# PSUM layout and transpose pipelining in the attention stage: bank-sized transpose pieces over three buffers, and a compact output accumulator

A Trainium2 kernel in raw Bass, reviewed for correctness before it was run.

## The reference

~~~python
import math
import jax, jax.numpy as jnp
from jax import lax
import numpy as np
D_MODEL = 1024
BATCH = 1
SEQ = 1024
DEPTH = 1
CHUNK = 64
D_MIX = D_MODEL
RWKV_HEADS = 8
RWKV_HEAD_DIM = 64
RWKV_WIDTH = RWKV_HEADS * RWKV_HEAD_DIM
DECAY_RANK = 64
A_RANK = 64
GATE_RANK = 128
GN_EPS = 64e-5
ATTN_HEADS = 8
ATTN_HEAD_DIM = 64
ATTN_WIDTH = ATTN_HEADS * ATTN_HEAD_DIM
IDX_HEADS = 8
IDX_DIM = 64
MAX_TOPK = 256
Q_BLOCK = 64
REL_BUCKETS = 32
REL_MAX_DISTANCE = 128
D_FF = 4 * D_MODEL
PLE_DIM = 256
NORM_EPS = 1e-6
LN_EPS = 1e-6
NEG_INF = -1e30
RWKV_SPLITS = (RWKV_WIDTH, DECAY_RANK, RWKV_WIDTH, RWKV_WIDTH, A_RANK, GATE_RANK)
RWKV_COLS = sum(RWKV_SPLITS)
DSA_SPLITS = (ATTN_WIDTH, ATTN_WIDTH, ATTN_WIDTH, IDX_HEADS * IDX_DIM, IDX_DIM, IDX_HEADS)
DSA_COLS = sum(DSA_SPLITS)
IN_COLS = RWKV_COLS + DSA_COLS
kernel_name = 'hybrid_rwkv7_dsa_stream_block'
def _split(z, sizes):
    idx, acc = [], 0
    for s in sizes[:-1]:
        acc += s
        idx.append(acc)
    return jnp.split(z, idx, axis=-1)
def rms_norm(x, g):
    xf = x.astype(jnp.float32)
    y = xf * lax.rsqrt(jnp.mean(xf * xf, axis=-1, keepdims=True) + NORM_EPS) * g.astype(jnp.float32)
    return y.astype(x.dtype)
def t5_bucket(rel):
    half = REL_BUCKETS // 2
    max_exact = half // 2
    ret = jnp.where(rel > 0, half, 0)
    n = jnp.abs(rel)
    nf = jnp.maximum(n, 1).astype(jnp.float32)
    large = max_exact + (jnp.log(nf / max_exact) / math.log(REL_MAX_DISTANCE / max_exact)
                         * (half - max_exact)).astype(jnp.int32)
    large = jnp.minimum(large, half - 1)
    return ret + jnp.where(n < max_exact, n, large)
def rwkv7_time_mix(z, mu, w0, w2, a0, a2, g2, k_k, k_a, r_k, ln_g, ln_b):
    B, S, _ = z.shape
    H, N = RWKV_HEADS, RWKV_HEAD_DIM
    f32 = jnp.float32
    z = z.astype(f32)
    z_prev = jnp.pad(z, ((0, 0), (1, 0), (0, 0)))[:, :-1]
    z = z + (z_prev - z) * mu.astype(f32)
    r, zw, k, v, za, zg = _split(z, RWKV_SPLITS)
    w_log = -jax.nn.softplus(-(w0.astype(f32) + jnp.tanh(zw) @ w2.astype(f32))) - 0.5
    decay = jnp.exp(-jnp.exp(w_log))
    a = jax.nn.sigmoid(a0.astype(f32) + za @ a2.astype(f32))
    g = jax.nn.sigmoid(zg) @ g2.astype(f32)
    hs = lambda t: t.reshape(B, S, H, N)
    r, decay, k, v, a = hs(r), hs(decay), hs(k), hs(v), hs(a)
    kk = k * k_k.astype(f32).reshape(H, N)
    kk = kk / jnp.maximum(jnp.sqrt(jnp.sum(kk * kk, axis=-1, keepdims=True)), 1e-12)
    k = k * (1.0 + (a - 1.0) * k_a.astype(f32).reshape(H, N))
    def step(state, inp):
        r_t, w_t, k_t, v_t, kk_t, a_t = inp
        sa = jnp.einsum('bhvk,bhk->bhv', state, -kk_t)
        state = (state * w_t[:, :, None, :]
                 + sa[..., :, None] * (kk_t * a_t)[..., None, :]
                 + v_t[..., :, None] * k_t[..., None, :])
        return state, jnp.einsum('bhvk,bhk->bhv', state, r_t)
    seq_first = lambda t: jnp.swapaxes(t, 0, 1)
    state0 = jnp.zeros((B, H, N, N), f32)
    _, o = lax.scan(step, state0, (seq_first(r), seq_first(decay), seq_first(k),
                                   seq_first(v), seq_first(kk), seq_first(a)))
    o = seq_first(o)
    mean = jnp.mean(o, axis=-1, keepdims=True)
    var = jnp.mean(jnp.square(o - mean), axis=-1, keepdims=True)
    o = (o - mean) * lax.rsqrt(var + GN_EPS) * ln_g.astype(f32).reshape(H, N) + ln_b.astype(f32).reshape(H, N)
    o = o + jnp.sum(r * k * r_k.astype(f32), axis=-1, keepdims=True) * v
    return o.reshape(B, S, RWKV_WIDTH) * g
def dsa_attention(z, k_ln_g, k_ln_b, rel_bias):
    B, S, _ = z.shape
    f32 = jnp.float32
    q, k, v, qi, ki, wi = _split(z, DSA_SPLITS)
    q = q.reshape(B, S, ATTN_HEADS, ATTN_HEAD_DIM)
    k = k.reshape(B, S, ATTN_HEADS, ATTN_HEAD_DIM)
    v = v.reshape(B, S, ATTN_HEADS, ATTN_HEAD_DIM)
    qi = qi.reshape(B, S, IDX_HEADS, IDX_DIM).astype(f32)
    kf = ki.astype(f32)
    k_mean = jnp.mean(kf, axis=-1, keepdims=True)
    k_var = jnp.mean(jnp.square(kf - k_mean), axis=-1, keepdims=True)
    ki = (kf - k_mean) * lax.rsqrt(k_var + LN_EPS) * k_ln_g.astype(f32) + k_ln_b.astype(f32)
    wi = wi.astype(f32) * IDX_HEADS ** -0.5
    topk = min(MAX_TOPK, S // 4)
    n_blocks = S // Q_BLOCK
    key_pos = jnp.arange(S)
    scale = ATTN_HEAD_DIM ** -0.5
    idx_scale = IDX_DIM ** -0.5
    gather = jax.vmap(lambda t, i: t[i])
    table = rel_bias.astype(f32)
    def block(blk):
        t0 = blk * Q_BLOCK
        q_pos = t0 + jnp.arange(Q_BLOCK)
        chunk_end = (q_pos // CHUNK + 1) * CHUNK
        qb = lax.dynamic_slice_in_dim(q, t0, Q_BLOCK, axis=1).astype(f32)
        qib = lax.dynamic_slice_in_dim(qi, t0, Q_BLOCK, axis=1)
        wib = lax.dynamic_slice_in_dim(wi, t0, Q_BLOCK, axis=1)
        act = jax.nn.relu(jnp.einsum('bqhd,bsd->bqsh', qib, ki) * idx_scale)
        score = jnp.einsum('bqsh,bqh->bqs', act, wib)
        score = jnp.where(key_pos[None, None, :] < chunk_end[None, :, None], score, -jnp.inf)
        _, sel = lax.top_k(score, topk)
        valid = sel < chunk_end[None, :, None]
        k_sel = gather(k, sel).astype(f32)
        v_sel = gather(v, sel).astype(f32)
        bias = table[t5_bucket(sel - q_pos[None, :, None])]
        logits = jnp.einsum('bqhd,bqkhd->bqkh', qb, k_sel) * scale + bias
        logits = jnp.where(valid[..., None], logits, NEG_INF)
        probs = jax.nn.softmax(logits, axis=2)
        return jnp.einsum('bqkh,bqkhd->bqhd', probs, v_sel)
    o = lax.map(block, jnp.arange(n_blocks))
    return jnp.swapaxes(o, 0, 1).reshape(B, S, ATTN_WIDTH)
def setup_inputs(seed: int = 0) -> dict:
    key = jax.random.key(seed)
    ks = iter(jax.random.split(key, 32))
    nrm = lambda shape, s: jax.random.normal(next(ks), shape, jnp.float32) * s
    gain = lambda shape: 1.0 + nrm(shape, 0.05)
    H, N = RWKV_HEADS, RWKV_HEAD_DIM
    return {
        'x': nrm((BATCH, SEQ, D_MODEL), 1.0),
        'p': nrm((DEPTH, BATCH, SEQ, PLE_DIM), 1.0),
        'w_in': nrm((DEPTH, D_MODEL, IN_COLS), D_MODEL ** -0.5),
        'shift_mu': jax.random.uniform(next(ks), (DEPTH, RWKV_COLS), jnp.float32),
        'rwkv_w0': nrm((DEPTH, RWKV_WIDTH), 1.0) - 1.0,
        'rwkv_w2': nrm((DEPTH, DECAY_RANK, RWKV_WIDTH), 0.5 * DECAY_RANK ** -0.5),
        'rwkv_a0': nrm((DEPTH, RWKV_WIDTH), 0.1),
        'rwkv_a2': nrm((DEPTH, A_RANK, RWKV_WIDTH), 0.5 * A_RANK ** -0.5),
        'rwkv_g2': nrm((DEPTH, GATE_RANK, RWKV_WIDTH), GATE_RANK ** -0.5),
        'rwkv_k_k': 0.85 + nrm((DEPTH, RWKV_WIDTH), 0.05),
        'rwkv_k_a': 1.0 + nrm((DEPTH, RWKV_WIDTH), 0.05),
        'rwkv_r_k': nrm((DEPTH, H, N), 0.1),
        'rwkv_ln_g': gain((DEPTH, RWKV_WIDTH)),
        'rwkv_ln_b': nrm((DEPTH, RWKV_WIDTH), 0.02),
        'idx_k_ln_g': gain((DEPTH, IDX_DIM)),
        'idx_k_ln_b': nrm((DEPTH, IDX_DIM), 0.02),
        'rel_bias': nrm((REL_BUCKETS, ATTN_HEADS), 0.5),
        'w_out': nrm((DEPTH, D_MIX, D_MODEL), D_MIX ** -0.5),
        'w_ffn1': nrm((DEPTH, D_MODEL, D_FF), D_MODEL ** -0.5),
        'w_ffn2': nrm((DEPTH, D_FF, D_MODEL), D_FF ** -0.5),
        'w_ple': nrm((DEPTH, PLE_DIM, D_MODEL), PLE_DIM ** -0.5),
        'w_ple_gate': nrm((DEPTH, D_MODEL, D_MODEL), D_MODEL ** -0.5),
        'norm_mix_pre': gain((DEPTH, D_MODEL)),
        'norm_mix_post': gain((DEPTH, D_MODEL)),
        'norm_ffn_pre': gain((DEPTH, D_MODEL)),
        'norm_ffn_post': gain((DEPTH, D_MODEL)),
        'norm_ple_pre': gain((DEPTH, D_MODEL)),
        'norm_ple_post': gain((DEPTH, D_MODEL)),
    }
def reference(x, p, w_in, shift_mu, rwkv_w0, rwkv_w2, rwkv_a0, rwkv_a2, rwkv_g2,
              rwkv_k_k, rwkv_k_a, rwkv_r_k, rwkv_ln_g, rwkv_ln_b, idx_k_ln_g, idx_k_ln_b,
              rel_bias, w_out, w_ffn1, w_ffn2, w_ple, w_ple_gate,
              norm_mix_pre, norm_mix_post, norm_ffn_pre, norm_ffn_post,
              norm_ple_pre, norm_ple_post):
    for i in range(DEPTH):
        h = rms_norm(x, norm_mix_pre[i])
        z = h @ w_in[i]
        z_rwkv, z_dsa = z[..., :RWKV_COLS], z[..., RWKV_COLS:]
        y_rwkv = rwkv7_time_mix(z_rwkv, shift_mu[i], rwkv_w0[i], rwkv_w2[i], rwkv_a0[i],
                                rwkv_a2[i], rwkv_g2[i], rwkv_k_k[i], rwkv_k_a[i],
                                rwkv_r_k[i], rwkv_ln_g[i], rwkv_ln_b[i])
        y_dsa = dsa_attention(z_dsa, idx_k_ln_g[i], idx_k_ln_b[i], rel_bias)
        mix = jnp.concatenate([y_rwkv, y_dsa], axis=-1).astype(x.dtype) @ w_out[i]
        x = x + rms_norm(mix, norm_mix_post[i])
        h = rms_norm(x, norm_ffn_pre[i])
        f = jnp.square(jax.nn.relu(h @ w_ffn1[i])) @ w_ffn2[i]
        x = x + rms_norm(f, norm_ffn_post[i])
        gate = jax.nn.sigmoid(rms_norm(x, norm_ple_pre[i]) @ w_ple_gate[i])
        x = x + rms_norm((p[i] @ w_ple[i]) * gate, norm_ple_post[i])
    return x
_drawn_inputs = setup_inputs
def setup_inputs(seed=0):
    import zlib
    import numpy as np
    out = dict(_drawn_inputs(seed))
    spreads = {}
    factors = {'rwkv_k_k': 19.687,
     'rwkv_ln_b': 4.167,
     'idx_k_ln_g': 2.935,
     'idx_k_ln_b': 19.26,
     'norm_ple_pre': 5.697}
    for name, (base, spread) in spreads.items():
        noise = np.random.default_rng([zlib.crc32(name.encode()), seed]).standard_normal(out[name].shape)
        drawn = base * np.exp(spread * noise) if base else spread * noise
        out[name] = __import__('jax').numpy.asarray(drawn.astype(out[name].dtype))
    for name, factor in factors.items():
        out[name] = (out[name] * factor).astype(out[name].dtype)
    return out
~~~

## The kernel before

This version passed the check below.

Parts that the change does not touch are left out, as marked.

~~~python
from contextlib import ExitStack
from dataclasses import dataclass
import numpy as np
import concourse.bass as bass
from concourse import mybir
from concourse.alu_op_type import AluOpType as ALU
F32 = mybir.dt.float32
F32R = mybir.dt.float32r
U32 = mybir.dt.uint32
I32 = mybir.dt.int32
ACT = mybir.ActivationFunctionType
P = 128
SEQ = 1024
D = 1024
KB = D // P
HALF = 512
NH = SEQ // HALF
DFF = 4096
PLE = 256
TILES = SEQ // P
CHUNK = 64
HEADS = 8
PAIRS = HEADS // 2
N = 64
TOPK = 256
NEG = -1e30
FMIN = -3.0e38
KAPPA = float(np.exp(-0.5))
NORM_EPS = 1e-6
LN_EPS = 1e-6
GN_EPS = 64e-5
WA_BLK, G_BLK, PAIR_BLK = 0, 1, 2
QI_BLK, KI_BLK, AV_BLK, Q_BLK, AK_BLK = 14, 18, 19, 23, 27
ZBLKS = 31
MIX_PRE, MIX_POST, FFN_PRE, FFN_POST, PLE_PRE, PLE_POST = range(6)
MU_R, MU_K, MU_V, W0, A0, K_K, K_A, R_K = range(8)
LEVELS = (1, 2, 4, 8, 16, 32)
CI = 0
CB = CI + P
CM = CB + P
CE = CM + 2 * N
CP = CE + N
CW = CP + len(LEVELS) * 2 * N
BWIN = 2 * P
BVEC = 3 * P
REL0 = 1 - 2 * P
IDX = 64
FIRST = TOPK // P
class Scope(ExitStack):
# ... lines 50 to 56 left out
    def sb(self, name, shape, dtype):
        return self.enter_context(self.nc.sbuf_tensor(f"{name}_{self.tag}", shape, dtype))
    def pb(self, name, shape, dtype):
        return self.enter_context(self.nc.psum_tensor(f"{name}_{self.tag}", shape, dtype))
    def sem(self, name):
        if not self.numbers:
            self.callback(self.clear)
        got = self.enter_context(self.nc.semaphore(f"{name}_{self.tag}"))
# ... lines 65 to 117 left out
class Weights:
# ... lines 119 to 129 left out
    def start_rounding(self, act):
        for u in range(2):
            act.wait_ge(self.loaded[u], 16)
            act.activation(self.hi[u][:, :], self.raw[:, u, :], ACT.Copy).then_inc(self.rounded, 1)
    def start_remainders(self, pool):
        self.credit_split(pool)
# ... lines 136 to 139 left out
    def credit_multiplied(self, pe):
        pe.sem_inc(self.multiplied, 2)
    def load(self, sp, tile, j, u):
        sp.wait_ge(self.split, j + 1)
        sp.dma_start(self.raw[:, u, :], tile).then_inc(self.loaded[u], 16)
    def round(self, act, j, i, u):
        act.wait_ge(self.loaded[u], i * 16 + 16)
        act.wait_ge(self.multiplied, j + 1)
        act.activation(self.hi[u][:, :], self.raw[:, u, :], ACT.Copy).then_inc(self.rounded, 1)
    def remainder(self, pool, j, u):
        pool.wait_ge(self.rounded, j + 1)
# ... lines 151 to 181 left out
class HalfNorm:
    QS = HALF // P
# ... lines 184 to 204 left out
    def add(self, pool, i, k):
        if k > 0:
# ... lines 207 to 209 left out
            pool.tensor_tensor(self.total[:, :], self.total[:, :], self.sq[:, n % self.ring, :], ALU.add).then_inc(self.added, 1)
    def sum(self, pe, i, apart=0):
        pe.wait_ge(self.added, (i + 1) * (KB - 1) - apart)
        need(pe, self.rooted, i)
# ... lines 214 to 244 left out
def from_mix_on(nc, io, sources, common, gains):
    POST = [Plan(8.5, 9, 8, 9, (3, 3, 2)), Plan(26, 27, 26, 27, (1,) * 8),
            Plan(82, 83, 82, 83, (1,) * 8), Plan(145, 145.625, 145, 145, (3, 3, 2)),
            Plan(155.5, 156, 155, 156, (2, 2, 2, 2)), Plan(UNITS, UNITS, UNITS, UNITS, (8,))]
    PRE = [Plan(13.25, 13.75, 13, 13, (2, 3, 3)), Plan(36, 37, 36, 37, (1,) * 8),
           Plan(92, 93, 92, 93, (1,) * 8), Plan(148.75, 149.125, 148, 149, (3, 3, 2))]
    P_AFTER = {148: (144, 145), 149: (146, 147), 150: (148, 149), 151: (150, 151), 153: (152,), 154: (153,), 155: (154,),
               156: (155,), 157: (156,), 158: (157,), 159: (158, 159)}
    PLE_AT = 147
    APART = (0, 0, 0, 0, 0, 2)
    POST_GAIN, PRE_GAIN = (MIX_POST, FFN_POST, PLE_POST), (FFN_PRE, PLE_PRE)
    RING = 4
    PB = PLE // P
# ... lines 258 to 280 left out
    with Scope(nc) as ctx:
# ... lines 282 to 373 left out
        def _(act):
            def round_weights(g):
                if g < UNITS:
                    act.wait_ge(loaded[g % RING], 16 * (g // RING + 1))
                    act.activation(wh[:, g % RING, :], w_raw[:, g % RING, :], ACT.Copy).then_inc(rounded, 1)
            def round_row(h, k):
                act.wait_ge(rows_loaded[k], 16 * (h + 1))
                act.activation(hi[:, k, cut[h]], rows[:, k, :], ACT.Copy).then_inc(rows_rounded, 1)
            def round_p(h):
                act.wait_ge(p_loaded, 16 * (h + 1))
                act.activation(p_hi, p_raw[h], ACT.Copy).then_inc(ple_rounded, 1)
            for k in range(KB // 2, KB):
                load_row(act, 0, k)
# ... lines 387 to 392 left out
            for s in range(1, UNITS + 1):
                g = s - 1
                if g < FFN0:
                    act.wait_ge(multiplied, g + 1)
                    act.activation(y[:, g % KB, cut[half_of(g)]], acc[:, 2 * (g % 2), :], ACT.Copy).then_inc(copied, 1)
                elif is_up(g):
                    n = up_before(g)
# ... lines 400 to 420 left out
                if is_up(g):
                    n = up_before(g)
                    act.wait_ge(freed, g - FFN0 + 1)
                    act.activation(fh[:, n % CB4, :], sq[:, n % 2, :], ACT.Copy).then_inc(up_hi, 1)
                if s <= KB:
                    round_row(1, s - 1)
# ... lines 427 to 433 left out
                if s == PLE_AT - 1:
                    act.wait_ge(ple_loaded, 16 * PB)
                    act.activation(fh, ple_raw, ACT.Copy).then_inc(ple_rounded, 1)
                    round_p(0)
                for i, plan in enumerate(PRE):
                    if s == plan.invert:
                        nx.take_root(act, i)
                    for k in plan.blocks(s):
                        act.wait_ge(nx.scaled, i * KB + k + 1)
                        act.activation(hi[:, k, cut[i % 2]], normed[:, k % 2, :], ACT.Copy).then_inc(h_hi, 1)
        @block.gpsimd
        def _(pool):
# ... lines 446 to 458 left out
        def _(pe):
            def norm_steps(at):
                for norm, plans in ((ny, POST), (nx, PRE)):
                    for i, plan in enumerate(plans):
# ... lines 463 to 490 left out
            def down_unit(g):
# ... lines 492 to 496 left out
                for k in range(CB4):
                    if g % (2 * CB4) == CB4:
                        pe.wait_ge(up_ready, done - CB4 + k + 1)
                    for m in range(2):
                        col = slice((2 * k + m) * P, (2 * k + m + 1) * P)
# ... lines 502 to 610 left out
A_T, R_T, B_T, K_T, V_T, BONUS, GATE = range(7)
class StreamedNorm(HalfNorm):
    def square(self, act, k, src):
        need(act, self.summed, k - self.ring + 1)
        act.activation(self.sq[:, k % self.ring, :], src, ACT.Square).then_inc(self.squared, 1)
    def sum(self, pe, k):
        pe.wait_ge(self.squared, k + 1)
        for t in range(self.QS):
# ... lines 619 to 624 left out
ORDER = [KI_BLK] + [QI_BLK + b for b in range(PAIRS)] + list(range(QI_BLK)) + [b + p for b in (Q_BLK, AK_BLK, AV_BLK) for p in range(PAIRS)]
INDEX_BLKS = 1 + PAIRS
def project_index(nc, io, common, gain, x, hi, lo, qz, kiT, wi, w):
    units = [(0, 0), (1, 0), (0, 1), (1, 1)] + [(j, h) for j in range(2, INDEX_BLKS) for h in range(NH)]
    done_after = {u: n for n, u in enumerate(units)}
    KEY_TURNED, KEY_BACK = (2, 0), (3, 1)
    cut = [slice(h * HALF, (h + 1) * HALF) for h in range(NH)]
    with Scope(nc) as ctx:
# ... lines 633 to 660 left out
        def _(act):
# ... lines 662 to 664 left out
            def round_row(h, k):
                act.wait_ge(nx[h].scaled, k + 1)
                act.activation(hi[:, k, cut[h]], normed[:, k % 2, :], ACT.Copy).then_inc(hi_ready, 1)
            def copy(n):
                j, h = units[n]
                to = zki[:, cut[h]] if j == 0 else qz[:, j - 1, cut[h]]
                act.wait_ge(*((w.multiplied, j + 3) if h else (half_done, j + 1)))
                if n == 0:
                    act.wait_ge(nx[1].summed, KB)
                act.activation(to, acc[:, n % 2, :], ACT.Copy).then_inc(copied, 1)
            for k in range(KB):
                square(0, k)
            nx[0].take_root(act)
            act.wait_ge(w.loaded[0], 16)
            act.activation(w.hi[0][:, :], w.raw[:, 0, :], ACT.Copy).then_inc(w.rounded, 1)
            for k in range(4):
                square(1, k)
            for k in range(KB):
# ... lines 683 to 685 left out
                if k == 4:
                    act.wait_ge(w.loaded[1], 16)
                    act.activation(w.hi[1][:, :], w.raw[:, 1, :], ACT.Copy).then_inc(w.rounded, 1)
            nx[1].take_root(act)
            for k in range(KB):
# ... lines 691 to 774 left out
def project_and_select(nc, io, zT, hi, lo, out, rw, dec, score, mask, causal, room, va, near, vec, w):
    WA, G, FIRST_PAIR, FIRST_Q, FIRST_V, BLKS = 5, 6, 7, 19, 27, 31
    HEAD = FIRST_PAIR + 3
    tiles = list(range(FIRST, TILES))
    T = len(tiles)
    BITS = 32
    BITS_AT = {WA: (0, 1, 2), G: (3, 4), FIRST_PAIR: (5, 6), FIRST_PAIR + 1: (7, 8), FIRST_PAIR + 2: (9,)}
    BITS_OF_PAIR = [(10,), (11, 12), (13,), (14, 15)]
    BITS_AT.update({22: (16, 17, 18), 23: (19, 20, 21), 24: (22, 23, 24), 25: (25, 26, 27), 26: (28, 29), 27: (30, 31)})
    BIAS_AT = {j: (2 * (j - 22), 2 * (j - 22) + 1) for j in range(22, 22 + HEADS // 2)}
    MASKS_AT = {28: (0, 1), 29: (2, 3), 30: (4, 5)}
    with Scope(nc) as ctx:
# ... lines 787 to 806 left out
        sk = nc.dram_tensor("bias_skewed", (HEADS, P * (BVEC + 1)), F32, kind="Internal").ap()
# ... lines 808 to 823 left out
        STORED = 16 * 7
# ... lines 825 to 828 left out
        def _(sp):
# ... lines 830 to 843 left out
            for p in range(PAIRS):
                if p + 1 < PAIRS:
                    if p:
                        sp.wait_ge(done, p)
                    load_parameters(p + 1)
                b = HEAD + 3 * p
                load(b + 2)
                load(b + 3)
                sp.wait_ge(done, p + 1)
                sp.wait_ge(vmixed, p + 1)
                sp.wait_ge(gate_copied, p + 1)
# ... lines 855 to 879 left out
        def _(act):
# ... lines 881 to 889 left out
            def copy(j):
# ... lines 891 to 903 left out
                act.wait_ge(w.multiplied, j + 3)
                act.activation(z[place(j)][:, 1:SEQ + 1], acc[:, j % 2, :], ACT.Copy).then_inc(copied, 1)
            def square_kk(p):
                act.wait_ge(kk_ready, p + 1)
                act.activation(sq[:, :], kk[:, :], ACT.Square).then_inc(squares, 1)
            def copy_values(j):
                b = j - FIRST_V
                act.wait_ge(v_done, b + 1)
                act.activation(va[:, :, b, :], ps_v[:, :].rearrange("s (t f) -> s t f", t=TILES), ACT.Copy).then_inc(v_copied, 1)
            for j in range(WA, HEAD):
                if j > WA:
# ... lines 915 to 917 left out
                if j == FIRST_PAIR + 1:
                    act.wait_ge(mixed_wg, 2)
                    act.activation(wa[0:N, :], out[0:N, 0, :], ACT.Tanh).then_inc(acted_wg, 1)
                    act.activation(wa[N:P, :], out[N:P, 0, :], ACT.Copy).then_inc(acted_wg, 1)
                    act.activation(sg[:, :], out[:, 1, :], ACT.Sigmoid).then_inc(acted_wg, 1)
                    square_kk(0)
            for p in range(PAIRS):
# ... lines 925 to 937 left out
                act.activation(e_neg, csum[:, :], ACT.Exp, scale=KAPPA).then_inc(exped, 1)
                act.activation(e_before[:, :], before[:, :], ACT.Exp, scale=-KAPPA).then_inc(exped, 1)
                act.wait_ge(exped, p * 3 + 1)
                act.activation(e_c[:, :], csum[:, :], ACT.Exp, scale=-KAPPA).then_inc(exped, 1)
                round_weights(b + 2)
                act.wait_ge(low_rank, p * 3 + 3)
                need(act, stored, p * STORED)
                act.activation(out[:, GATE, :], ps_g[:, :], ACT.Copy).then_inc(gate_copied, 1)
                copy(b + 1)
                round_weights(b + 3)
# ... lines 948 to 950 left out
                copy(b + 2)
            act.wait_ge(done, PAIRS)
            act.wait_ge(stored, PAIRS * STORED)
            for j in range(FIRST_Q + 3, BLKS):
# ... lines 955 to 957 left out
                for h in BIAS_AT.get(j, ()):
                    act.wait_ge(biased, h + 1)
                    act.activation(vec[:, h, :], ps_b[:, h % 2, 0:BVEC], ACT.Copy).then_inc(bias_copied, 1)
                if j > FIRST_V:
                    copy_values(j - 1)
                if j == BLKS - 1:
                    copy_values(j)
                for n in MASKS_AT.get(j, ()):
                    act.wait_ge(selected, n + 1)
                    act.wait_ge(skewed, 16 * HEADS)
                    act.activation(mask[tiles[n]][:, :], score[tiles[n]][:, :], ACT.Copy, scale=-NEG, bias=NEG).then_inc(mask_out, 1)
        @block.gpsimd
        def _(pool):
# ... lines 971 to 1046 left out
        def _(dve):
# ... lines 1048 to 1101 left out
            for p in range(PAIRS):
# ... lines 1103 to 1108 left out
                dve.wait_ge(summed, p * 2 + 1)
                dve.tensor_tensor(before[:, :], csum[:, :], rate, ALU.subtract).then_inc(summed, 1)
                link(dve.tensor_tensor(kk[:, :], kk[:, :], inv[:, :], ALU.mult))
                link(dve.tensor_scalar(one_less_ka[:, :], par[:, K_A:K_A + 1], -1.0, 1.0, ALU.mult, ALU.add))
# ... lines 1113 to 1123 left out
                dve.tensor_tensor(out[:, B_T, :], a, e_neg, ALU.mult)
                dve.tensor_tensor(out[:, K_T, :], k, e_neg, ALU.mult).then_inc(done, 1)
                if p + 1 < PAIRS:
                    shift(p + 1)
# ... lines 1128 to 1163 left out
def rwkv_chunks(nc, io, rw, dec, y):
    LV = len(LEVELS) - 1
    HH = HEADS // 2
    SLOTS = 5
    STEPS = range(-1, TILES + 2)
    BA, BR, KA, KR = range(4)
    TA, TB, TK, TV = range(4)
# ... lines 1171 to 1173 left out
    with Scope(nc) as ctx:
# ... lines 1175 to 1230 left out
        def _(sp):
# ... lines 1232 to 1241 left out
            for i in range(TILES):
                for h in range(2):
                    sp.wait_ge(y_gated[h], i + 1)
                    sp.dma_start(y.rearrange("(p i) f t -> p i f t", i=TILES)[2 * h:2 * h + 2, i].rearrange("q f t -> f q t"),
                                 yo[h][i % 2][:, :, :]).then_inc(stored[h][i % 2], 16)
                    if i + SLOTS < TILES:
                        load(i + SLOTS, h)
# ... lines 1249 to 1252 left out
        def _(pe):
# ... lines 1254 to 1277 left out
            def turn(h, s):
# ... lines 1279 to 1285 left out
                for x, which in enumerate((A_T, B_T, K_T, V_T)):
                    for q in range(2):
                        at = (x % 2 * 2 + q) * P
                        last = pe.transpose(bank[h][:, x // 2, at:at + P], fac[f % SLOTS][:, 2 * h + q, which, :], ident)
                last.then_inc(turned[h], 1)
            def a_and_r(F, c):
                blocks = F.rearrange("f x (c t) -> f (x c) t", c=2)
                return blocks[:, 2 * A_T + 1:2 * R_T + 1, :] if c is half[0] else blocks[:, 2 * A_T:2 * R_T + 2:3, :]
            def multiply_b(h, s):
# ... lines 1295 to 1298 left out
                F = fac[f % SLOTS]
# ... lines 1300 to 1307 left out
            def multiply_k(h, s):
# ... lines 1309 to 1313 left out
                F = fac[f % SLOTS]
# ... lines 1315 to 1416 left out
        def _(act):
            def copy_x(h, s, l):
                if not 0 <= s < TILES:
                    return
                act.wait_ge(level_x[h], LV * s + l + 1)
                act.activation(xs[h][:, :, :], ps_l[h][:, 0, :, :], ACT.Copy).then_inc(level_x_copied[h], 1)
            act.wait_ge(tab_ld, 32)
            act.wait_ge(eps_set, 1)
            for s, n, pieces in slots():
                copy_x(n % 2, s, n // 2)
                for h, k, at in pieces:
                    f, t, i = at + 1, at - 1, at - 2
                    if k == 0:
                        if f < TILES:
                            act.wait_ge(turned[h], f + 1)
                            need(act, kb_done[h], 2 * (f - 2))
                            act.activation(tm[h][f % 3][:, :, :, :, :], bank[h][:, :, :], ACT.Copy).then_inc(by_time[h], 1)
                        if 0 <= i < TILES:
                            act.wait_ge(stats[h], 8 * i + 8)
                            act.activation(std[h][:, :], mv[h][:, :, 1], ACT.Sqrt, bias=gn_eps[:, 0:1]).then_inc(rooted[h], 1)
                        if f < TILES:
                            need(act, wt_done[h], f - 2)
                            act.activation(tt[h][f % 3][:, :, :, :], unit, ACT.Copy).then_inc(unit_set[h], 1)
                    elif k == 4:
                        if 0 <= t < TILES:
                            act.wait_ge(tg_done[h], t + 1)
                        if f < TILES:
                            act.wait_ge(own_products[h], f + 1)
                            need(act, tg_done[h], f - 2)
                            pair = bank[h][:, :, :].rearrange("p b (x h w) -> p b x h w", x=2, h=HH)
                            act.activation(gg[h][f % 3][:, :, :], pair[:, 0, 0, :, :], ACT.Copy).then_inc(own_copied[h], 1)
                            need(act, u_ready[h], 2 * (f - 2))
                            act.activation(add[h][f % 3][:, :, N:2 * N], pair[:, 1, 0, :, :], ACT.Copy).then_inc(own_copied[h], 1)
                        if 0 <= t < TILES:
                            act.activation(add[h][t % 3][:, :, 0:N], bank[h][:, 0, HH * N:].rearrange("p (h w) -> p h w", h=HH), ACT.Copy).then_inc(tg_copied[h], 1)
                    elif k == 5:
                        if 0 <= t < TILES:
                            act.wait_ge(wt_done[h], t + 1)
                            act.activation(wt[h][:, :, :, :], bank[h][:, :, 0:2 * N], ACT.Copy).then_inc(wt_copied[h], 1)
        @block.gpsimd
        def _(pool):
# ... lines 1458 to 1462 left out
            for s, n, pieces in slots():
                for h, k, at in pieces:
# ... lines 1465 to 1473 left out
                    elif k == 4 and 0 <= i < TILES:
# ... lines 1475 to 1477 left out
                        need(pool, stored[h][i % 2], 16 * (i // 2))
                        pool.tensor_tensor(yo[h][i % 2][:, :, :], ysum[h][:, :, :], fac[i % SLOTS][:, 2 * h:2 * h + 2, GATE, :], ALU.mult).then_inc(y_gated[h], 1)
                    elif k in (6, 8) and 0 <= t < TILES:
                        n = 2 * t + k // 8
# ... lines 1482 to 1484 left out
        def _(dve):
# ... lines 1486 to 1491 left out
            dve.wait_ge(tab_ld, 32)
            for s, n, pieces in slots():
                if n % 2:
                    add_level(0, s, n // 2)
                elif n:
                    add_level(1, s, n // 2 - 1)
                else:
                    add_level(1, s - 1, LV - 1)
                for h, k, at in pieces:
                    f, t, i = at + 1, at - 1, at - 2
                    if k == 1:
                        if f < TILES:
# ... lines 1504 to 1506 left out
                            dve.wait_ge(unit_set[h], f + 1)
                            dve.copy_predicated(tt[h][f % 3][:, :, :, :], region(0, slice(0, 2)),
                                                by_head[h].rearrange("p h (x t) -> p x h t", x=4)[:, 0:4:3, :, :]).then_inc(t0_ready[h], 1)
                        if 0 <= i < TILES:
# ... lines 1511 to 1550 left out
def index_scores(nc, io, qz, kiT, wi, score, causal, w):
    tiles = list(range(FIRST, TILES))
    units = [(j, t, b) for j, t in enumerate(tiles) for b in range(PAIRS)]
    with Scope(nc) as ctx:
        rl = ctx.sb("index_relu", [P, 4, SEQ], F32)
        ps = [[ctx.pb(f"ps_index{v}{e}", [P, SEQ], F32) for e in range(2)] for v in range(2)]
        cl, multiplied, relued, summed, own = [ctx.sem(n) for n in ("causal_loaded", "multiplied", "relued", "summed", "own")]
        block = ctx.enter_context(nc.Block())
# ... lines 1559 to 1562 left out
        def _(pe):
            for m, (j, t, b) in enumerate(units):
                keys = (t + 1) * P
                if m >= 2:
                    pe.wait_ge(relued, 2 * (m - 1))
                for c in range(0, keys, HALF):
                    cut = slice(c, min(c + HALF, keys))
                    for e in range(2):
                        f = slice(e * IDX, (e + 1) * IDX)
                        last = pe.matmul(ps[m % 2][e][:, cut], qz[f, b, t * P:(t + 1) * P], kiT[f, cut], start=True, stop=True)
                last.then_inc(multiplied, 1)
# ... lines 1574 to 1577 left out
        def _(act):
            for m, (j, t, b) in enumerate(units):
                keys = (t + 1) * P
                if m == 1:
                    w.round(act, INDEX_BLKS + 1, (INDEX_BLKS + 1) // 2, (INDEX_BLKS + 1) % 2)
                act.wait_ge(multiplied, m + 1)
                for e in range(2):
                    n = 2 * m + e
                    if n >= 4:
                        act.wait_ge(summed, n - 3)
                    act.activation(rl[:, n % 4, 0:keys], ps[m % 2][e][:, 0:keys], ACT.Relu, scale=IDX ** -0.5).then_inc(relued, 1)
        @block.vector
        def _(dve):
            link = Link(dve, own)
            for m, (j, t, b) in enumerate(units):
                keys = (t + 1) * P
                for e in range(2):
                    n, h = 2 * m + e, 2 * b + e
                    dve.wait_ge(relued, n + 1)
                    if h == 0:
                        ins = dve.tensor_scalar(score[t][:, :], rl[:, n % 4, 0:keys], wi[:, t, 0:1], None, ALU.mult)
                    else:
                        ins = dve.scalar_tensor_tensor(score[t][:, :], rl[:, n % 4, 0:keys], wi[:, t, h:h + 1], score[t][:, :], ALU.mult, ALU.add)
                    ins.then_inc(summed, 1)
                    dve.wait_ge(summed, n + 1)
                if b == PAIRS - 1:
                    if j == 0:
                        dve.wait_ge(cl, 16)
                    link(dve.scalar_tensor_tensor(score[t][:, keys - BWIN:keys], causal[:, :], FMIN, score[t][:, keys - BWIN:keys], ALU.mult, ALU.add))
def attend(nc, io, zT, y, mask, va, near):
    ORDER = (7, 0, 6, 1, 5, 2, 4, 3)
    COUNT = PAIRS * TILES
    AHEAD = 2
    with Scope(nc) as ctx:
        ident = ctx.sb("identity", [P, P], F32)
        minus_one = ctx.sb("minus_one", [P, 1], F32)
        kT = [ctx.sb(f"keys{u}", [P, SEQ], F32) for u in range(2)]
        qT = [ctx.sb(f"queries{u}", [P, SEQ], F32) for u in range(2)]
        qs = [ctx.sb(f"queries_scaled{u}", [P, SEQ], F32) for u in range(2)]
        mh = [[ctx.sb(f"near_mask_and_bias{v}{e}", [P, BWIN], F32) for e in range(2)] for v in range(2)]
        pr = [[ctx.sb(f"probs{v}{e}", [P, SEQ], F32) for e in range(2)] for v in range(AHEAD + 1)]
        ptr = [[ctx.sb(f"probs_transposed{v}{e}", [P, SEQ], F32) for e in range(2)] for v in range(2)]
        top_far, top_near, neg = [ctx.sb(n, [P, 2], F32) for n in ("far_max", "near_max", "minus_row_max")]
        tot, inv = [ctx.sb(n, [P, 4, 2], F32) for n in ("row_sum", "inverse_sum")]
        yo = [ctx.sb(f"y_out{u}", [P, SEQ], F32) for u in range(2)]
        ps_s = [ctx.pb(f"ps_logits{e}", [P, SEQ], F32) for e in range(2)]
        ps_p = ctx.pb("ps_probs_transposed", [P, SEQ], F32)
        ps_o = [ctx.pb(f"ps_o{v}", [P, HALF], F32) for v in range(2)]
        loaded, stored = [[ctx.sem(f"{n}{u}") for u in range(2)] for n in ("kq_loaded", "y_stored")]
        (il, set_up, scaled, scored, biased, maxed, negated, exped, turned, turned_copied, weighted, inverted, divided,
         done) = [ctx.sem(n) for n in ("ident_loaded", "set_up", "q_scaled", "scored", "biased", "maxed", "negated", "exped", "turned",
                                       "turned_copied", "weighted", "inverted", "divided", "tile_done")]
        block = ctx.enter_context(nc.Block())
        tile = lambda k: (k // TILES, ORDER[k % TILES])
        def steps():
            for k in range(-AHEAD, COUNT + 2):
                yield k, [n if 0 <= n < COUNT else None for n in (k + AHEAD, k, k - 1, k - 2)]
        @block.sync
        def _(sp):
            def load(p):
                sp.dma_start(qT[p % 2][:, :], zT[Q_BLK + p]).then_inc(loaded[p % 2], 16)
                sp.dma_start(kT[p % 2][:, :], zT[AK_BLK + p]).then_inc(loaded[p % 2], 16)
            load(0)
            sp.dma_start(ident[:, :], io["table"][:, CI:CI + P]).then_inc(il, 16)
            load(1)
            for p in range(PAIRS):
                if p + 2 < PAIRS:
                    sp.wait_ge(scored, TILES * (p + 1))
                    load(p + 2)
                sp.wait_ge(done, TILES * (p + 1))
                sp.dma_start(y[p], yo[p % 2][:, :]).then_inc(stored[p % 2], 16)
            for u in range(2):
                sp.wait_ge(stored[u], 32)
        @block.gpsimd
        def _(pool):
            for k in range(COUNT):
                p, t = tile(k)
                keys, w = (t + 1) * P, min((t + 1) * P, BWIN)
                for e in range(2):
                    if k >= 2:
                        pool.wait_ge(maxed, 2 * (k - 2) + e + 1)
                    pool.tensor_tensor(mh[k % 2][e][:, BWIN - w:BWIN], mask[t][:, keys - w:keys], near[:, 2 * p + e, BWIN - w:BWIN], ALU.add).then_inc(biased, 1)
        @block.tensor
        def _(pe):
            def logits(k):
                p, t = tile(k)
                keys = (t + 1) * P
                pe.wait_ge(scaled, p + 1)
                if k >= 1:
                    pe.wait_ge(maxed, 2 * k)
                for c in range(0, keys, HALF):
                    cut = slice(c, min(c + HALF, keys))
                    for e in range(2):
                        f = slice(e * N, (e + 1) * N)
                        last = pe.matmul(ps_s[e][:, cut], qs[p % 2][f, t * P:(t + 1) * P], kT[p % 2][f, cut], start=True, stop=True)
                last.then_inc(scored, 1)
            def turn(k, e):
                p, t = tile(k)
                pe.wait_ge(divided, 2 * k + e + 1)
                if k >= 1 or e == 1:
                    pe.wait_ge(turned_copied, 2 * k + e)
                for b in range(t + 1):
                    last = pe.transpose(ps_p[:, b * P:(b + 1) * P], pr[k % (AHEAD + 1)][e][:, b * P:(b + 1) * P], ident[:, :])
                last.then_inc(turned, 1)
            def weigh(k):
                p, t = tile(k)
                pe.wait_ge(turned_copied, 2 * k + 2)
                if k >= 2:
                    pe.wait_ge(done, k - 1)
                for b in range(t + 1):
                    for e in range(2):
                        f = slice(e * N, (e + 1) * N)
                        last = pe.matmul(ps_o[k % 2][f, 0:P], va[:, b, p, f], ptr[k % 2][e][:, b * P:(b + 1) * P], start=(b == 0), stop=(b == t))
                last.then_inc(weighted, 1)
            pe.wait_ge(il, 16)
            for k, (ahead, now, before, past) in steps():
                if ahead is not None:
                    logits(ahead)
                if now is not None:
                    turn(now, 0)
                if before is not None:
                    weigh(before)
                if now is not None:
                    turn(now, 1)
        @block.scalar
        def _(act):
            def scale(p):
                act.wait_ge(loaded[p % 2], 32 * (p // 2 + 1))
                act.activation(qs[p % 2][:, :], qT[p % 2][:, :], ACT.Copy, scale=N ** -0.5).then_inc(scaled, 1)
            def copy(k, e):
                p, t = tile(k)
                act.wait_ge(turned, 2 * k + e + 1)
                if k >= 2:
                    act.wait_ge(weighted, k - 1)
                act.activation(ptr[k % 2][e][:, 0:(t + 1) * P], ps_p[:, 0:(t + 1) * P], ACT.Copy).then_inc(turned_copied, 1)
            def exponentials(k, e):
                p, t = tile(k)
                act.wait_ge(negated, 2 * k + e + 1)
                if k >= 4 and e == 0:
                    act.wait_ge(inverted, k - 3)
                x = pr[k % (AHEAD + 1)][e][:, 0:(t + 1) * P]
                act.activation(x, x, ACT.Exp, bias=neg[:, e:e + 1], accum_out=tot[:, k % 4, e:e + 1]).then_inc(exped, 1)
            scale(0)
            for k, (ahead, now, before, past) in steps():
                if k % TILES == 0 and k // TILES + 1 < PAIRS:
                    scale(k // TILES + 1)
                for e in range(2):
                    if now is not None:
                        copy(now, e)
                for e in range(2):
                    if ahead is not None:
                        exponentials(ahead, e)
        @block.vector
        def _(dve):
            dve.memset(minus_one[:, :], -1.0).then_inc(set_up, 1)
            dve.memset(top_far[:, :], 2 * NEG).then_inc(set_up, 1)
            dve.wait_ge(set_up, 2)
            def copy_y(k):
                p, t = tile(k)
                dve.wait_ge(weighted, k + 1)
                if k % TILES == 0 and p >= 2:
                    dve.wait_ge(stored[p % 2], 16 * (p // 2))
                dve.tensor_copy(yo[p % 2][:, t * P:(t + 1) * P], ps_o[k % 2][:, 0:P]).then_inc(done, 1)
            def row_max(k, e):
                p, t = tile(k)
                keys = (t + 1) * P
                w = min(keys, BWIN)
                to = pr[k % (AHEAD + 1)][e]
                dve.wait_ge(scored, k + 1)
                dve.wait_ge(biased, 2 * k + e + 1)
                if k >= 1:
                    dve.wait_ge(negated, 2 * (k - 1) + e + 1)
                if k > AHEAD:
                    dve.wait_ge(turned, 2 * (k - AHEAD - 1) + e + 1)
                if keys > w:
                    dve.tensor_tensor_reduce(to[:, 0:keys - w], ps_s[e][:, 0:keys - w], mask[t][:, 0:keys - w], 1.0, 2 * NEG,
                                             ALU.add, ALU.max, top_far[:, e:e + 1])
                dve.tensor_tensor_reduce(to[:, keys - w:keys], ps_s[e][:, keys - w:keys], mh[k % 2][e][:, BWIN - w:BWIN], 1.0, 2 * NEG,
                                         ALU.add, ALU.max, top_near[:, e:e + 1]).then_inc(maxed, 1)
            def negate(k, e):
                p, t = tile(k)
                dve.wait_ge(maxed, 2 * k + e + 1)
                if k >= 1:
                    dve.wait_ge(exped, 2 * (k - 1) + e + 1)
                if (t + 1) * P > BWIN:
                    dve.scalar_tensor_tensor(neg[:, e:e + 1], top_far[:, e:e + 1], top_near[:, e:e + 1], minus_one[:, :], ALU.max, ALU.mult).then_inc(negated, 1)
                else:
                    dve.tensor_scalar(neg[:, e:e + 1], top_near[:, e:e + 1], -1.0, None, ALU.mult).then_inc(negated, 1)
            def divide(k):
                p, t = tile(k)
                dve.wait_ge(exped, 2 * k + 2)
                dve.reciprocal(inv[:, k % 4, :], tot[:, k % 4, :]).then_inc(inverted, 1)
                dve.wait_ge(inverted, k + 1)
                for e in range(2):
                    x = pr[k % (AHEAD + 1)][e][:, 0:(t + 1) * P]
                    dve.tensor_scalar(x, x, inv[:, k % 4, e:e + 1], None, ALU.mult).then_inc(divided, 1)
            for k, (ahead, now, before, past) in steps():
                if ahead is not None:
                    row_max(ahead, 0)
                    row_max(ahead, 1)
                    negate(ahead, 0)
                    negate(ahead, 1)
                if 0 <= k + 1 < COUNT:
                    divide(k + 1)
                if before is not None:
                    copy_y(before)
def build(nc, io, zT, y_rwkv, y_attn):
    with Scope(nc) as ctx:
        ones = ctx.sb("ones", [P, P], F32)
        mean = ctx.sb("mean_column", [P, 1], F32)
        ident = ctx.sb("norm_identity", [P, P], F32)
        gains = ctx.sb("gain_cols", [P, 6, KB], F32)
        eps_t = ctx.sb("eps", [P, 1], F32)
        common = (eps_t, ones, mean, ident)
        with Scope(nc) as c2:
            loaded = c2.sem("gains_loaded")
            block = c2.enter_context(nc.Block())
            @block.sync
            def _(sp):
                sp.dma_start(gains[:, :, :], io["gains"]).then_inc(loaded, 16)
                sp.dma_start(ident[:, :], io["table"][:, CI:CI + P]).then_inc(loaded, 16)
                sp.wait_ge(loaded, 32)
            @block.vector
# ... lines 1801 to 1804 left out
        rw = nc.dram_tensor("rwkv_factors", (PAIRS, TILES, P, 7, P), F32, kind="Internal").ap()
        dec = ctx.sb("chunk_decays", [P, PAIRS, SEQ // CHUNK], F32)
        with Scope(nc) as c2:
# ... lines 1808 to 1814 left out
            vec = held[:, first[4]:first[4] + HEADS * BVEC].rearrange("p (h c) -> p h c", h=HEADS)
            va = room.rearrange("p (t b f) -> p t b f", t=TILES, b=PAIRS)
            with Scope(nc) as c3:
                hi = c3.sb("h_hi", [P, KB, SEQ], F32R)
# ... lines 1819 to 1822 left out
                with Scope(nc) as c4:
# ... lines 1824 to 1827 left out
                    index_scores(nc, io, qz, kiT, wi, score, causal, w)
                project_and_select(nc, io, zT, hi, lo, factors, rw, dec, score, mask, causal, room, va, near, vec, w)
            attend(nc, io, zT, y_attn, mask, va, near)
        rwkv_chunks(nc, io, rw, dec, y_rwkv)
        rows = [y_rwkv[p * TILES:(p + 1) * TILES].rearrange("i f t -> f i t") for p in range(PAIRS)]
        from_mix_on(nc, io, rows + [y_attn[p] for p in range(PAIRS)], common, gains)
def lay_out(inputs):
# ... lines 1835 to 1855 left out
    out = {
# ... lines 1857 to 1869 left out
        "idx_ln": np.tile(np.stack([a["idx_k_ln_g"][0], a["idx_k_ln_b"][0]], 1), (2, 1)),
# ... lines 1871 to 1876 left out
def kernel(**inputs):
# ... lines 1878 to 1881 left out
    io = {n: nc.dram_tensor(n, v.shape, mybir.dt.from_np(v.dtype), kind="ExternalInput").ap() for n, v in arrays.items()}
    io["out"] = nc.dram_tensor("out", (P, KB, SEQ), F32, kind="ExternalOutput").ap()
    zT = nc.dram_tensor("zT", (ZBLKS, P, SEQ), F32, kind="Internal").ap()
    y_rwkv = nc.dram_tensor("y_rwkv", (PAIRS * TILES, P, P), F32, kind="Internal").ap()
    y_attn = nc.dram_tensor("y_attention", (PAIRS, P, SEQ), F32, kind="Internal").ap()
# ... lines 1887 to 1891 left out
~~~

## The change

The attention stage used one two-bank PSUM tile for the transposed probabilities, so the tensor engine had to wait for each copy-out before it could turn the next head. The change cuts each transpose into pieces of at most 512 keys and rotates them over three one-bank buffers, with the semaphores `turned` and `turned_copied` now counted per piece. The bank for the third buffer comes from packing the two 128-column output accumulators into one tile, `ps_o` of shape `[P, 2, P]`. The arithmetic is meant to stay the same while transposes and copies overlap more.

~~~diff
--- before.py
+++ after.py
@@ -1620,16 +1620,22 @@
         top_far, top_near, neg = [ctx.sb(n, [P, 2], F32) for n in ("far_max", "near_max", "minus_row_max")]
         tot, inv = [ctx.sb(n, [P, 4, 2], F32) for n in ("row_sum", "inverse_sum")]
         yo = [ctx.sb(f"y_out{u}", [P, SEQ], F32) for u in range(2)]
         ps_s = [ctx.pb(f"ps_logits{e}", [P, SEQ], F32) for e in range(2)]
-        ps_p = ctx.pb("ps_probs_transposed", [P, SEQ], F32)
-        ps_o = [ctx.pb(f"ps_o{v}", [P, HALF], F32) for v in range(2)]
+        ps_p = [ctx.pb(f"ps_probs_transposed{v}", [P, HALF], F32) for v in range(3)]
+        ps_o = ctx.pb("ps_o", [P, 2, P], F32)
         loaded, stored = [[ctx.sem(f"{n}{u}") for u in range(2)] for n in ("kq_loaded", "y_stored")]
         (il, set_up, scaled, scored, biased, maxed, negated, exped, turned, turned_copied, weighted, inverted, divided,
          done) = [ctx.sem(n) for n in ("ident_loaded", "set_up", "q_scaled", "scored", "biased", "maxed", "negated", "exped", "turned",
                                        "turned_copied", "weighted", "inverted", "divided", "tile_done")]
         block = ctx.enter_context(nc.Block())
         tile = lambda k: (k // TILES, ORDER[k % TILES])
+        def pieces(k, e):
+            before = sum(2 * (tile(x)[1] * P // HALF + 1) for x in range(k)) + e * (tile(k)[1] * P // HALF + 1)
+            keys = (tile(k)[1] + 1) * P
+            return [(before + n, slice(c, min(c + HALF, keys))) for n, c in enumerate(range(0, keys, HALF))]
+        def pieces_to(k, e):
+            return pieces(k, e)[-1][0] + 1
         def steps():
             for k in range(-AHEAD, COUNT + 2):
                 yield k, [n if 0 <= n < COUNT else None for n in (k + AHEAD, k, k - 1, k - 2)]
         @block.sync
@@ -1673,22 +1679,22 @@
                 last.then_inc(scored, 1)
             def turn(k, e):
                 p, t = tile(k)
                 pe.wait_ge(divided, 2 * k + e + 1)
-                if k >= 1 or e == 1:
-                    pe.wait_ge(turned_copied, 2 * k + e)
-                for b in range(t + 1):
-                    last = pe.transpose(ps_p[:, b * P:(b + 1) * P], pr[k % (AHEAD + 1)][e][:, b * P:(b + 1) * P], ident[:, :])
-                last.then_inc(turned, 1)
+                for n, cut in pieces(k, e):
+                    need(pe, turned_copied, n - 2)
+                    for at in range(cut.start, cut.stop, P):
+                        last = pe.transpose(ps_p[n % 3][:, at - cut.start:at - cut.start + P], pr[k % (AHEAD + 1)][e][:, at:at + P], ident[:, :])
+                    last.then_inc(turned, 1)
             def weigh(k):
                 p, t = tile(k)
-                pe.wait_ge(turned_copied, 2 * k + 2)
+                pe.wait_ge(turned_copied, pieces_to(k, 1))
                 if k >= 2:
                     pe.wait_ge(done, k - 1)
                 for b in range(t + 1):
                     for e in range(2):
                         f = slice(e * N, (e + 1) * N)
-                        last = pe.matmul(ps_o[k % 2][f, 0:P], va[:, b, p, f], ptr[k % 2][e][:, b * P:(b + 1) * P], start=(b == 0), stop=(b == t))
+                        last = pe.matmul(ps_o[f, k % 2, :], va[:, b, p, f], ptr[k % 2][e][:, b * P:(b + 1) * P], start=(b == 0), stop=(b == t))
                 last.then_inc(weighted, 1)
             pe.wait_ge(il, 16)
             for k, (ahead, now, before, past) in steps():
                 if ahead is not None:
@@ -1705,12 +1711,13 @@
                 act.wait_ge(loaded[p % 2], 32 * (p // 2 + 1))
                 act.activation(qs[p % 2][:, :], qT[p % 2][:, :], ACT.Copy, scale=N ** -0.5).then_inc(scaled, 1)
             def copy(k, e):
                 p, t = tile(k)
-                act.wait_ge(turned, 2 * k + e + 1)
                 if k >= 2:
                     act.wait_ge(weighted, k - 1)
-                act.activation(ptr[k % 2][e][:, 0:(t + 1) * P], ps_p[:, 0:(t + 1) * P], ACT.Copy).then_inc(turned_copied, 1)
+                for n, cut in pieces(k, e):
+                    act.wait_ge(turned, n + 1)
+                    act.activation(ptr[k % 2][e][:, cut], ps_p[n % 3][:, 0:cut.stop - cut.start], ACT.Copy).then_inc(turned_copied, 1)
             def exponentials(k, e):
                 p, t = tile(k)
                 act.wait_ge(negated, 2 * k + e + 1)
                 if k >= 4 and e == 0:
@@ -1736,9 +1743,9 @@
                 p, t = tile(k)
                 dve.wait_ge(weighted, k + 1)
                 if k % TILES == 0 and p >= 2:
                     dve.wait_ge(stored[p % 2], 16 * (p // 2))
-                dve.tensor_copy(yo[p % 2][:, t * P:(t + 1) * P], ps_o[k % 2][:, 0:P]).then_inc(done, 1)
+                dve.tensor_copy(yo[p % 2][:, t * P:(t + 1) * P], ps_o[:, k % 2, :]).then_inc(done, 1)
             def row_max(k, e):
                 p, t = tile(k)
                 keys = (t + 1) * P
                 w = min(keys, BWIN)
@@ -1747,9 +1754,9 @@
                 dve.wait_ge(biased, 2 * k + e + 1)
                 if k >= 1:
                     dve.wait_ge(negated, 2 * (k - 1) + e + 1)
                 if k > AHEAD:
-                    dve.wait_ge(turned, 2 * (k - AHEAD - 1) + e + 1)
+                    dve.wait_ge(turned, pieces_to(k - AHEAD - 1, e))
                 if keys > w:
                     dve.tensor_tensor_reduce(to[:, 0:keys - w], ps_s[e][:, 0:keys - w], mask[t][:, 0:keys - w], 1.0, 2 * NEG,
                                              ALU.add, ALU.max, top_far[:, e:e + 1])
                 dve.tensor_tensor_reduce(to[:, keys - w:keys], ps_s[e][:, keys - w:keys], mh[k % 2][e][:, BWIN - w:BWIN], 1.0, 2 * NEG,
~~~

## The check

The check is the build for the chip, then a run in the instruction-level simulator with its race detector on. The run must end, and the outputs must be finite and agree with the reference within bounds. The ways it can end:

A. it passes
B. a data race: two accesses to the same memory (SBUF, PSUM or DRAM) that nothing orders, a PSUM bank conflict among them
C. a semaphore race: a wait that different increments can meet, or an increment or clear that is not ordered with a wait and can change what the wait sees
D. deadlock or hang: instructions wait on each other for ever, whether the build finds the cycle, the simulator stops, or the run times out
E. NaN or inf turns up in an output or on the way
F. wrong values: finite, but they differ from the reference by more than the check allows
G. a read of memory that was never written or still holds another tile's data, or an access out of bounds
H. the build refuses the kernel: no space, an operand or instruction that the hardware rules do not allow, or a check of the builder such as low-precision accumulation
I. the chip stops the program with an error

## The review, before the run

**PSUM space.** `ps_s` takes 2 × 4 KiB, `ps_p` 3 × 2 KiB and `ps_o` 2 × 128 × 4 B = 1 KiB. In banks that is 4 + 3 + 1 = 8 of 8, so it fits. The three `ps_p` tiles are one bank each. Both halves of `ps_o` lie in one bank, where the old code gave each a whole bank of 512 columns and used only 128.

**Piece counts.** `t * P // HALF + 1` is 1 for t = 0..3 and 2 for t = 4..7. `range(0, (t+1)*P, HALF)` gives the same numbers, including t = 3 (512 keys, one piece). That is 24 pieces per pair and 96 in all. PE increments `turned` once per piece in the order (k,0), (k,1), (k+1,0). ACT copies in the same order, so the counts agree.

**`ps_p` reuse.** Piece n waits for `turned_copied` ≥ n−2, so pieces 0..n−3 are copied, and n−3 is the previous user of slot n % 3. ACT waits for `turned` ≥ n+1 before it reads. Safe, and each slot is its own bank.

**`ptr` and `pr`.** `copy` still waits for `weighted` ≥ k−1 before it overwrites `ptr[k % 2]`. `weigh` waits for `pieces_to(k, 1)`, which covers both heads. `row_max` waits for `pieces_to(k-AHEAD-1, e)` before it rewrites `pr[k % 3]`. Safe.

**Deadlock.** The deepest case is `turn(k,1)` with two pieces. Its second piece needs the first piece of (k,0) copied. ACT makes that copy in step k after `weighted` ≥ k−1, which PE supplies in step k−1. No cycle.

**Accumulation bits.** The heads' groups sit in quadrants 0–1 and 2–3, so interleaving them is fine. `start` of `weigh(k)` clears the bits of the whole bank, including the other half, but that half's group is closed and its data stays. Values are not harmed by this.

**`ps_o` across engines.** This deserves the least trust. PE writes `ps_o[f, k % 2, :]` in `weigh(k)`. DVE reads `ps_o[:, k % 2, :]` in `copy_y(k)`. The guard in `weigh` is unchanged: `pe.wait_ge(done, k - 1)`. It proves that `copy_y(0..k-2)` finished, which protects the same half. It does not prove that `copy_y(k-1)` finished, and that copy now reads the other half of the same bank, on the same quadrants.

An indirect order could rescue it, so here is everything PE passes before `weigh(k)` in its step k+1:
- `logits(k+3)` waits for `maxed` ≥ 2(k+3), the row maxima of tile k+2, which DVE issues at the start of its step k.
- `turn(k+1,0)` waits for `divided` ≥ 2k+3, the first division of tile k+1, also in DVE step k.
- `turned_copied` comes from ACT's `copy(k,1)`. ACT's earlier waits on DVE reach `negated` for tile k+1, in DVE step k−1.

DVE issues `copy_y(k-1)` last in step k, after `divide(k+1)`. Every one of those waits is met before it. `copy_y(k-1)` itself waits for `weighted` ≥ k, and at the first tile of pairs 2 and 3 also for `stored`. The two are therefore unordered, starting with `weigh(1)` against `copy_y(0)`.

Overlap is also plausible in time. When tile k+1 is t = 0, PE needs only one transpose after the first division before it starts `weigh(k)`. DVE still has a short division and then the copy.

The Trainium skill's PSUM page says that a TensorE write and a VectorE read on one bank and quadrant collide even at disjoint columns, and that PSUM must be guarded by bank. The former layout made `done` ≥ k−1 sufficient. With one bank the wait would have to be `done` ≥ k, or the halves need separate banks. The conflict should be reported before any value is compared.

**Numerics.** The operations and their order per element are unchanged.

Chances: A 9%, B 84%, C 1%, D 1%, E 1%, F 1%, G 1%, H 1%, I 1%.

Forecast: B.

## The result

The version failed with a data race.

~~~text
PsumBankConflict: PSUM bank conflict (core 0): PE WRITE(ps_o_9) and the earlier DVE READ(ps_o_9) both use PSUM bank 7, partitions 0-31, and nothing orders them: the earlier instruction is DVE instruction #616 and engine PE is only synchronized with DVE instructions through #614. Two engines may not access one 2048-byte PSUM bank within the same 32-partition quadrant at the same time, reads included and whether or not their bytes overlap (here partitions 0-127 on DVE and 0-63 on PE): the bank is one single-ported RAM per partition and the hardware does not arbitrate. On trn2 the NEFF runs to completion and NRT reports TRAINIUM_NC_ERROR_TYPE_PSUM_COLLISION (NRT_EXEC_COMPLETED_WITH_ERR, code 1004), a colliding read can return corrupted data and a colliding Activation or DVE write is mostly dropped; measured for every pairing of a PE write, an Activation read or write and a DVE read or write in one block, clean across quadrants and across banks. Order the two with a semaphore wait, or put them on different banks. (neuron-cc's scheduler fences such pairs, in a pass concourse does not run; Tile serializes the accesses to each PSUM bank.)
Prior Instruction I-5576 : DVE TensorCopy wait:S[weighted_9]>=1 out=[dt.float32@y_out0_9_set+896:[[1024, 128], [1, 128]]] in=[dt.float32@ps_o_9_set:[[256, 128], [1, 128]]]  update:S[tile_done_9]++1
Current Instruction I-4203 :  PE Matmult wait:S[turned_copied_9]>=6 out=[dt.float32@ps_o_9_set+128:[[256, 64], [1, 128]]] in=[dt.float32@probs_transposed10_9_set:[[1024, 128], [1, 128]], dt.float32@x_then_factors_then_masks_and_values_3_set+7168:[[11264, 128], [1, 64]]] start_tensor_calc=True stop_tensor_calc=True tile_size=(128, 64) tile_position=(0, 0) 
~~~

## The repair

A later version passed the same check. Against the failing version:

~~~diff
--- before.py
+++ after.py
@@ -1682,20 +1682,19 @@
                 pe.wait_ge(divided, 2 * k + e + 1)
                 for n, cut in pieces(k, e):
                     need(pe, turned_copied, n - 2)
                     for at in range(cut.start, cut.stop, P):
                         last = pe.transpose(ps_p[n % 3][:, at - cut.start:at - cut.start + P], pr[k % (AHEAD + 1)][e][:, at:at + P], ident[:, :])
                     last.then_inc(turned, 1)
             def weigh(k):
                 p, t = tile(k)
                 pe.wait_ge(turned_copied, pieces_to(k, 1))
-                if k >= 2:
-                    pe.wait_ge(done, k - 1)
+                need(pe, done, k)
                 for b in range(t + 1):
                     for e in range(2):
                         f = slice(e * N, (e + 1) * N)
                         last = pe.matmul(ps_o[f, k % 2, :], va[:, b, p, f], ptr[k % 2][e][:, b * P:(b + 1) * P], start=(b == 0), stop=(b == t))
                 last.then_inc(weighted, 1)
             pe.wait_ge(il, 16)
             for k, (ahead, now, before, past) in steps():
                 if ahead is not None:
                     logits(ahead)
~~~

## Why

The fault is a pair of lines, one changed and one left alone. The changed line is `ps_o = ctx.pb("ps_o", [P, 2, P], F32)`, which puts both output accumulators into 1 KiB of one 2 KiB bank. The line left alone, in `weigh`, is `if k >= 2:` with `pe.wait_ge(done, k - 1)`.

In the old layout each accumulator was a `[P, HALF]` F32 tile, a whole bank. Waiting until `copy_y(k-2)` had finished was then enough, because that was the last reader of bank `k % 2`. With both halves in one bank, `copy_y(k-1)` reads the bank that `weigh(k)` writes, on the same partitions, and nothing waits for it.

The tool's operands give the trips:
- The DVE copy writes `y_out0` at +896, which is 7 × 128. Tile t = 7 of an even pair, with the wait `weighted` ≥ 1 = k + 1, is `copy_y(0)`. It reads `ps_o` at offset 0, the half for k = 0.
- The PE matmul writes `ps_o` at +128, the half for an odd k. Its wait is `turned_copied` ≥ 6. Tile 0 (t = 7) has two pieces per head and tile 1 (t = 0) has one, so `pieces_to(1, 1)` is 4 + 2 = 6. This is `weigh(1)`, with e = 0 and its only block b = 0.

`weigh(1)` skips the `done` wait altogether. It is also the first place where the fault can appear, since `weigh(0)` has no copy before it.

The reported gap fits the code. The newest DVE work that PE has waited for before `weigh(1)` is in `turn(2, 0)`: `divided` ≥ 5, the first division of tile 2. In the DVE stream the second division of tile 2 follows, then `copy_y(0)`, whose `weighted` wait is attached to the copy itself. The copy is therefore two instructions after the last one PE knows of, which agrees with #614 and #616.

The repair replaces the two lines by `need(pe, done, k)`. `done` rises by one per `copy_y`, so `weigh(k)` now starts only after `copy_y(0)` to `copy_y(k-1)`. Together with `dve.wait_ge(weighted, k + 1)`, this alternates writes and reads of the whole bank. The hazard itself is gone, so this is a cure. It adds no cycle: `copy_y(k-1)` closes DVE step k, and what DVE waits for up to there comes from work that precedes `weigh(k)`.

The price is that the two halves no longer let the copy of one tile overlap the multiplication of the next; the time lost was not measured. The piece-wise `ps_p` buffers, the piece counts and the changed `turned` waits are untouched by the repair and pass with it.

The evidence does not settle whether the two accesses overlapped in time, or what values the failing version would have produced. The body of `need` is not printed. Its use with `n - 2`, which starts negative, suggests that it skips a wait for a count that is not positive.

## On a chip

Yes, whenever the two accesses overlap in time, which no run above shows. By the Trainium skill's PSUM page, a TensorE write and a VectorE read on one bank and quadrant raise a collision even at disjoint columns: the run ends with status 1004, and the read, here the copy into `yo`, mostly gets wrong data.

## The review in hindsight

The review was right, down to the pair: "The two are therefore unordered, starting with `weigh(1)` against `copy_y(0)`." Two steps decided it. It read `done` ≥ k−1 as a guard of one half rather than of the bank, and it then listed the waits PE passes before `weigh(k)` to rule out an indirect order. It left out `scaled`, which proves nothing newer about DVE. The latest DVE work on that list is the first division of tile k+1, which fits the two-instruction gap in the report.

One flaw is in the remedy. It offered "or the halves need separate banks" beside the wait. By its own space count that does not fit: four banks for `ps_s`, three for `ps_p` and two for the accumulators make nine, and there are eight. With three transpose buffers kept, of the two remedies it named only the stronger wait remained, and that is what the repair used.

## What to carry to other kernels

When PSUM tiles are packed together to free a bank, recheck every wait that was sized for separate banks: a guard that protects the same slot two trips back must now cover the neighbour's reader one trip back. The Trainium skill's PSUM page asks for guards by bank and quadrant, so disjoint columns do not help. To see whether an indirect order is missing for such a pair, list the latest instruction of the other engine that each earlier wait proves finished, directly or through a third engine: an access that comes after all of these in that engine's stream is left unordered by them.
